# A change to a kernel

A Trainium2 kernel in Tile for eight cores. Each change is traced through the code before it is run; then its result is given, and at the end why.

## The inputs

From the reference program:

~~~python
D_MODEL = 2048
BATCH = 1
SEQ = 256
DEPTH = 1
GDN_HEAD_DIM = 128
GDN_HEADS = D_MODEL // GDN_HEAD_DIM
GDN_WIDTH = GDN_HEADS * GDN_HEAD_DIM
CONV_K = 4
CHUNK = 64
SWA_HEAD_DIM = 64
SWA_Q_HEADS = D_MODEL // SWA_HEAD_DIM
SWA_KV_HEADS = SWA_Q_HEADS // 8
SWA_Q_WIDTH = SWA_Q_HEADS * SWA_HEAD_DIM
SWA_KV_WIDTH = SWA_KV_HEADS * SWA_HEAD_DIM
WINDOW = 128
N_BRANCH = 2
D_FF = 4 * D_MODEL
PROJ_SIZES = (3 * GDN_WIDTH, GDN_WIDTH, GDN_HEADS, GDN_HEADS, SWA_Q_WIDTH, SWA_KV_WIDTH, SWA_KV_WIDTH, N_BRANCH * D_MODEL)
D_IN = 3 * GDN_WIDTH + GDN_WIDTH + 2 * GDN_HEADS + SWA_Q_WIDTH + 2 * SWA_KV_WIDTH + N_BRANCH * D_MODEL
NORM_EPS = 1e-6
kernel_name = "hybrid_gdn_swa_gated_parallel_trunk"
_drawn_inputs = setup_float32
def setup_float32(seed: int = 0) -> dict:
    key = jax.random.key(0)
    ks = jax.random.split(key, 16)
    f32 = jnp.float32
    nrm = lambda k, shape, scale: jax.random.normal(k, shape, f32) * scale
    dt = jnp.exp(jax.random.uniform(ks[5], (DEPTH, GDN_HEADS), f32, np.log(1e-3), np.log(1e-1)))
    return {
        "x": jax.random.normal(ks[0], (BATCH, SEQ, D_MODEL), f32),
        "norm1_g": 1.0 + nrm(ks[1], (DEPTH, D_MODEL), 0.02),
        "w_in": nrm(ks[2], (DEPTH, D_MODEL, D_IN), D_MODEL ** -0.5),
        "conv_w": nrm(ks[3], (DEPTH, CONV_K, 3 * GDN_WIDTH), CONV_K ** -0.5),
        "a_log": jnp.log(jax.random.uniform(ks[4], (DEPTH, GDN_HEADS), f32, 1.0, 16.0)),
        "dt_bias": dt + jnp.log(-jnp.expm1(-dt)),
        "gdn_norm_g": 1.0 + nrm(ks[6], (DEPTH, GDN_HEAD_DIM), 0.02),
        "attn_sinks": nrm(ks[7], (DEPTH, SWA_Q_HEADS), 0.5),
        "w_branch_gdn": nrm(ks[8], (DEPTH, GDN_WIDTH, D_MODEL), GDN_WIDTH ** -0.5),
        "w_branch_swa": nrm(ks[9], (DEPTH, SWA_Q_WIDTH, D_MODEL), SWA_Q_WIDTH ** -0.5),
        "w_out": nrm(ks[10], (DEPTH, D_MODEL, D_MODEL), D_MODEL ** -0.5),
        "norm2_g": 1.0 + nrm(ks[11], (DEPTH, D_MODEL), 0.02),
        "w_ff_up": nrm(ks[12], (DEPTH, D_MODEL, D_FF), D_MODEL ** -0.5),
        "w_ff_down": nrm(ks[13], (DEPTH, D_FF, D_MODEL), D_FF ** -0.5),
        "final_norm_g": 1.0 + nrm(ks[14], (D_MODEL,), 0.02),
    }
def setup_float32(seed=0):
    import zlib
    import numpy as np
    out = dict(_drawn_inputs(seed))
    spreads = {}
    factors = {'norm1_g': 4.347,
     'gdn_norm_g': 8.0,
     'attn_sinks': 142.203,
     'norm2_g': 12.745,
     'final_norm_g': 21.416}
    for name, (base, spread) in spreads.items():
        noise = np.random.default_rng([zlib.crc32(name.encode()), seed]).standard_normal(out[name].shape)
        drawn = base * np.exp(spread * noise) if base else spread * noise
        out[name] = jnp.asarray(drawn.astype(out[name].dtype))
    for name, factor in factors.items():
        out[name] = (out[name] * factor).astype(out[name].dtype)
    return out
def setup_inputs():
    return {k: jnp.asarray(v).astype(jnp.bfloat16) for k, v in setup_float32(0).items()}
~~~

## The kernel

This version passes the check below. Parts that the changes do not touch are left out, as marked.

~~~python
import numpy as np
import concourse.bass as bass
from concourse import mybir
BF = mybir.dt.bfloat16
F32 = mybir.dt.float32
ACT = mybir.ActivationFunctionType
OP = mybir.AluOpType
AX = mybir.AxisListType
ALL8 = ("core_a", "core_b", "hbm")
EPS = 1e-6
def input_shard_spec():
    return {
# ... lines 13 to 22 left out
    }
def _constants():
    i = np.arange(128)
    r, c = i[:, None], i[None, :]
# ... lines 27 to 43 stand in the diff
    out = outs[0]
    V, S, T, G, SP = nc.vector, nc.scalar, nc.tensor, nc.gpsimd, nc.sync
    np_f32, np_bf, np_sl = _constants()
    cf_d = nc.inline_tensor(np_f32, name="c_f32")
    cb_d = nc.inline_tensor(np_bf.astype(mybir.dt.np(BF)), name="c_bf16")
# ... lines 49 to 51 left out
    with ctx:
        cp = ctx.enter_context(tc.tile_pool(name="const", bufs=1))
        wp = ctx.enter_context(tc.tile_pool(name="weights", bufs=1))
        ep = ctx.enter_context(tc.tile_pool(name="gathered", bufs=1))
        pp = ctx.enter_context(tc.tile_pool(name="psum", bufs=1, space=bass.MemoryType.PSUM))
        def big(name, dt=F32):
# ... lines 58 to 69 stand in the diff
        ev_q = ep.tile([128, 8, 2], BF, name="ev_q")
        R_PIECES = [(0, 0, 4), (1, 0, 2), (1, 2, 1), (1, 3, 1)]
        F_PIECES = [(0, 0, 4), (1, 0, 3), (1, 3, 1)]
        ev_r = [ev_s[0][:]]
# ... lines 74 to 80 stand in the diff
            tc.collective(replica_groups=[list(range(8))], shared_outs=shared, sems=16)
        )
        sems = iter(cc.sems)
        A2A = "R p S f -> S p R f"
        def gather(dst, src, rearrange=None):
            sem = next(sems)
            inc = cc.remote_dma_broadcast_einops(
                dst, src, remote_sem=sem, repeat=None if rearrange else "R p f -> S p R f", rearrange=rearrange
            )
            cc.wait_inc(sem, inc, acquire=[dst])
# ... lines 91 to 97 stand in the diff
        early = ExitStack()
        wk = early.enter_context(tc.tile_pool(name="early", bufs=1))
        x = ins["x"]
        xs = [wk.tile([128, 2048], BF, name=f"xs{i}", tag=f"X{i}") for i in range(2)]
        for i in range(2):
            SP.dma_start(out=xs[i][:], in_=x[0, i * 128 : (i + 1) * 128, :])
        pid = SP.partition_id()
        pidv = V.partition_id()
        col = pid * 256
        cb = cp.tile([128, 6, 128], BF, name="cb")
        S.dma_start(out=cb[:, 0, :], in_=cb_d[:, 0:128])
        rows = cp.tile([42, 128], BF, name="rows")
        S.dma_start(out=rows[24:40, :], in_=ins["norm1_g"][0, :].rearrange("(k p) -> k p", p=128))
        S.dma_start(out=rows[40:42, :], in_=ins["norm2_g"][0, :].rearrange("(k p) -> k p", p=128))
        ident, onesb = cb[:, 0, :], cb[:, 1, :]
        cw = ins["conv_w"]
        w_in = ins["w_in"]
        for s in range(3):
            SP.dma_start(
                out=rows[s * 8 : (s + 1) * 8, :],
                in_=cw[0, :, bass.ds(col + s * 2048, 256)].rearrange("j (h p) -> j h p", p=128),
            )
        def load_cols(t, c0, start, width, parts=1):
            n = 16 // parts
            for i in range(parts):
                SP.dma_start(
                    out=t[:, i * n : (i + 1) * n, c0 : c0 + width],
                    in_=w_in[0, i * n * 128 : (i + 1) * n * 128, start if isinstance(start, slice) else bass.ds(start, width)].rearrange(
                        "(k p) c -> p k c", p=128
                    ),
                )
        def load_in(name, start, tag, parts=2):
            t = wp.tile([128, 16, 256], BF, name=name, tag=tag)
            load_cols(t, 0, start, 256, parts)
            return t
        bc = cp.tile([128, 8], BF, name="bc")
        w_ba = wp.tile([128, 16, 32], BF, name="w_ba")
        load_cols(w_ba, 0, slice(8192, 8224), 32)
        w_k = load_in("w_k", col + 2048, "W0", 4)
# ... lines 137 to 156 stand in the diff
        w_z = load_in("w_z", col + 6144, "W3")
        gnb = cp.tile([128, 128], BF, name="gnb")
        SP.dma_start(out=gnb[:], in_=ins["gdn_norm_g"][0:1, :].to_broadcast([128, 128]))
        w_gs = load_in("w_gs", col + 12832, "W5")
        w_gg = load_in("w_gg", col + 10784, "W6")
        def load_sq(name, key, tag):
            t = wp.tile([128, 16, 256], BF, name=name, tag=tag)
# ... lines 164 to 170 left out
        xm = ep.tile([128, 2, 256], BF, name="xm")
        SP.dma_start(out=xm[:], in_=x[0, :, bass.ds(col, 256)].rearrange("(i p) c -> p i c", p=128))
        w_bg = load_sq("w_bg", "w_branch_gdn", "W8")
        w_o = load_sq("w_o", "w_out", "W9")
        gfb = cp.tile([128, 256], BF, name="gfb")
        SP.dma_start(out=gfb[:], in_=ins["final_norm_g"][:].unsqueeze(0).to_broadcast([128, 256]))
        w_u = []
        for i in range(4):
            t = wp.tile([128, 4, 1024], BF, name=f"w_u{i}", tag=f"W{(0, 1, 2, 4)[i]}")
# ... lines 180 to 185 left out
            w_u.append(t)
        w_d = []
        for n in range(4):
            t = wp.tile([128, 2, 2048], BF, name=f"w_d{n}", tag=f"W{(3, 5, 6, 7)[n]}")
            for j in range(2):
                r0 = (2 * n + j) * 128
# ... lines 192 to 233 stand in the diff
                for k in range(16):
                    T.matmul(
                        p[:, m * 256 : (m + 1) * 256],
                        w[:, k, m * 128 : (m + 1) * 128],
                        hT[:, k, :],
                        start=(k == 0),
                        stop=(k == 15),
                    )
            return p
        vba = side("vba")
        for i in range(2):
            for k in range(16):
                T.matmul(
                    vba[:, i * 32 : (i + 1) * 32], hT[:, k, i * 128 : (i + 1) * 128], w_ba[:, k, :], start=(k == 0), stop=(k == 15)
# ... lines 248 to 250 left out
        beta = wk.tile([128, 4], F32, name="beta")
        S.activation(beta[:].rearrange("p (i h) -> p i h", i=2), ba[:, :, 0, :], ACT.Tanh, scale=0.5)
        uu = wk.tile([128, 4], F32, name="uu")
        u3 = uu[:].rearrange("p (i h) -> p i h", i=2)
        V.tensor_tensor(u3, ba[:, :, 1, :], bc[:, 2:4].unsqueeze(1).broadcast_to([128, 2, 2]), OP.add)
        nabs = wk.tile([128, 4], F32, name="nabs")
        V.scalar_tensor_tensor(nabs[:], uu[:], -1.0, uu[:], OP.mult, OP.min)
        S.activation(nabs[:], nabs[:], ACT.Exp)
        ea = wk.tile([128, 2], F32, name="ea")
        S.activation(ea[:], bc[:, 0:2], ACT.Exp)
        lb = cp.tile([128, 1], F32, name="lb")
        G.memset(lb[:], 1.0)
        S.activation(nabs[:], nabs[:], ACT.Ln, bias=lb[:])
        V.tensor_scalar(beta[:], beta[:], 0.5, 0.5, OP.mult, OP.add)
        V.scalar_tensor_tensor(uu[:], uu[:], 0.0, nabs[:], OP.max, OP.add)
        gg = wk.tile([128, 4], F32, name="gg")
        V.scalar_tensor_tensor(
            gg[:].rearrange("p (i h) -> p i h", i=2), u3, -1.0, ea[:].unsqueeze(1).broadcast_to([128, 2, 2]), OP.mult, OP.mult
        )
        ggb = wk.tile([128, 4, 128], F32, name="ggb", tag="ggb")
        V.tensor_copy(ggb[:], gg[:].unsqueeze(2).broadcast_to([128, 4, 128]))
        decp = side("decp")
        T.matmul(decp[:, 0:4], upper, gg[:], start=True, stop=True)
        dec = wk.tile([128, 4], F32, name="dec")
        V.tensor_copy(dec[:], decp[:, 0:4])
# ... lines 276 to 307 stand in the diff
                    d = 3 - j
                    V.scalar_tensor_tensor(y[:, d:256], src[:, 0 : 256 - d], convw(s, h, j), y[:, d:256], OP.mult, OP.add)
                S.activation(th[:], y[:], ACT.Tanh, scale=0.5)
                V.scalar_tensor_tensor(sl[:, h, :], th[:], 1.0, y[:], OP.add, OP.mult)
# ... lines 312 to 321 stand in the diff
            return ps
        def at(t):
            return lambda h: t[:, h, :]
        def mm2(p, lhs, rhs):
            for h in range(2):
                T.matmul(p[:, h * 128 : (h + 1) * 128], lhs(h), rhs(h), start=True, stop=True)
            return p
        def mm2i(p, lhs, rhs):
            for h in range(2):
                T.matmul(p[:, h * 128 : (h + 1) * 128], ident, ident, start=True, stop=False)
                T.matmul(p[:, h * 128 : (h + 1) * 128], lhs(h), rhs(h), start=False, stop=True)
            return p
        def p2(p):
            return p[:, 0:256].rearrange("p (u i) -> p u i", u=2)
        def idr(h):
# ... lines 337 to 402 stand in the diff
                for h in range(2):
                    T.transpose(vtp[:, 256 + h * 128 : 384 + h * 128], kn[:, h, 0:128], ident)
                V.tensor_tensor(
                    kd[:],
                    vtp[:, 256:512].rearrange("p (u i) -> p u i", u=2),
                    kdc[:].unsqueeze(2).broadcast_to([128, 2, 128]),
                    OP.mult,
# ... lines 410 to 422 stand in the diff
        rb = wk.tile([128, 2, 128], BF, name="rb")
        for h in range(2):
# ... lines 425 to 433 stand in the diff
        for c in range(2):
            kq = mm2(side(f"kq{c}"), lambda h: unit(kn, 2 * c + h), lambda h: unit(qn, 2 * c + h))
            t = wk.tile([128, 2, 128], BF, name=f"PT{c}")
            V.tensor_tensor(t[:], p2(kq), gamT[:, 2 * c : 2 * c + 2, :], OP.mult)
            PT.append(t)
        qd = wk.tile([128, 2, 128], BF, name="qd")
        G.tensor_tensor(qd[:], qn[:, :, 128:256], ebc[:], OP.mult)
        pz = big("p_z")
        for i in range(2):
            for k in range(16):
# ... lines 444 to 457 stand in the diff
            rs = wk.tile([128, 2], F32, name=f"ors{i}")
            for h in range(2):
                S.activation(jk[:, h * 128 : (h + 1) * 128], po[:, h * 128 : (h + 1) * 128], ACT.Square, accum_out=rs[:, h : h + 1])
            V.scalar_tensor_tensor(rs[:], rs[:], 1.0 / 128, qe[:, 2 * i : 2 * i + 2], OP.mult, OP.add)
            G.tensor_tensor(rs[:], rs[:], mhalf[:, 0:2], OP.pow)
            og = wk.tile([128, 2, 128], BF, name=f"og{i}")
            for h in range(2):
# ... lines 465 to 507 stand in the diff
            sc = wk.tile([128, 4, n], F32, name=f"sc{blk}", tag="X1")
# ... lines 509 to 525 stand in the diff
            V.tensor_tensor(es[:], sinkf, mx[:], OP.subtract)
            S.activation(es[:], es[:], ACT.Exp)
# ... lines 528 to 534 stand in the diff
                V.tensor_scalar(P[:, h, :], P[:, h, :], rsum[:, h : h + 1], None, OP.mult)
            ptp = side("ptp", BF)
            for h in range(4):
                for kc in range(blk + 1):
                    o = (h * (blk + 1) + kc) * 128
                    T.transpose(ptp[:, o : o + 128], P[:, h, kc * 128 : (kc + 1) * 128], ident)
            pts = wk.tile([128, 4, blk + 1, 128], BF, name=f"pts{blk}", tag="pts")
            V.tensor_copy(pts[:].rearrange("p a b c -> p (a b c)"), ptp[:, 0 : 4 * n])
            po = side("po")
            for pr in range(2):
                steps = [(pos, kc) for pos in range(2) for kc in range(blk + 1)]
# ... lines 546 to 552 stand in the diff
                    )
            send = wk.tile([128, 256], BF, name=f"send_s{blk}")
# ... lines 555 to 564 stand in the diff
            for i in range(2):
                T.transpose(xtp[:, m * 256 + i * 128 : m * 256 + (i + 1) * 128], xm[:, i, m * 128 : (m + 1) * 128], ident)
        xT = ep.tile([128, 2, 256], F32, name="xT")
        V.tensor_copy(xT[:].rearrange("p a t -> p (a t)"), xtp[:, 0:512])
        g2 = colv[:, 40:42]
        g2h = cp.tile([128, 2], F32, name="g2h")
        V.tensor_scalar(g2h[:], g2, 0.5, None, OP.mult)
        xTg = ep.tile([128, 2, 256], F32, name="xTg")
        for m in range(2):
            V.tensor_scalar(xTg[:, m, :], xT[:, m, :], g2[:, m : m + 1], None, OP.mult)
        def wide(w, src, name):
            p = big(name)
            for m in range(2):
                for k in range(16):
                    T.matmul(
                        p[:, m * 128 : (m + 1) * 128],
                        w[:, k, m * 128 : (m + 1) * 128],
                        src[:, k // 2, (k % 2) * 128 : (k % 2 + 1) * 128],
                        start=(k == 0),
# ... lines 584 to 597 stand in the diff
            V.scalar_tensor_tensor(m2[:], tgg[:, :, t], 1.0, p2(pyg), OP.add, OP.mult)
# ... lines 599 to 607 stand in the diff
        sqs = []
        for i in range(2):
            t = slice(i * 128, (i + 1) * 128)
            po = wide(w_o, ev_m[i], "p_o")
            xg = wk.tile([128, 2, 128], BF, name=f"xg{i}")
            for m in range(2):
                V.scalar_tensor_tensor(
                    xg[:, m, :], po[:, m * 128 : (m + 1) * 128], g2h[:, m : m + 1], xTg[:, m, t], OP.mult, OP.add
                )
            gather(ev_x[i][:], xg[:].rearrange("p a b -> p (a b)"))
            V.scalar_tensor_tensor(x1[:, :, t], p2(po), 0.5, xT[:, :, t], OP.mult, OP.add)
            sq = wk.tile([128, 2, 128], BF, name=f"xsq{i}")
            S.activation(sq[:], x1[:, :, t], ACT.Square)
            sqs.append(sq)
        def stats():
            ps = side("pss")
            for i in range(2):
                for m in range(2):
                    T.matmul(ps[:, i : i + 1], sqs[i][:, m, :], onesb[:, 0:1], start=(m == 0), stop=(m == 1))
            V.tensor_copy(ssp[:], ps[:, 0:2])
            gather(ev_q[:], ssp[:])
            x1p = side("x1p")
            for i in range(2):
                for m in range(2):
                    T.transpose(x1p[:, i * 256 + m * 128 : i * 256 + (m + 1) * 128], x1[:, m, i * 128 : (i + 1) * 128], identf)
            S.copy(x1t[:].rearrange("p a t -> p (a t)"), x1p[:])
            V.tensor_reduce(rr[:], ev_q[:].rearrange("p r i -> p i r"), AX.X, OP.add)
            V.tensor_scalar(rr[:], rr[:], 1.0 / 2048, EPS, OP.mult, OP.add)
            V.reciprocal(rr[:], rr[:])
        x1t = wk.tile([128, 2, 256], F32, name="x1t")
        rr = wk.tile([128, 2], F32, name="rr")
        aT = wk.tile([128, 2, 8, 128], BF, name="aT")
        for i in range(2):
            for f4 in range(2):
                pu = big("p_u")
                for f in range(4):
                    for k in range(16):
                        ff = f4 * 4 + f
                        T.matmul(
# ... lines 647 to 651 left out
                        )
                rl = wk.tile([128, 512], BF, name="rl", bufs=2)
                S.activation(rl[:], pu[:], ACT.Relu)
                V.tensor_tensor(aT[:, i, f4 * 4 : f4 * 4 + 4, :].rearrange("p f t -> p (f t)"), rl[:], rl[:], OP.mult)
# ... lines 656 to 678 stand in the diff
            i, q, n = R_PIECES[j]
            px = side("px")
            for r in range(8):
                T.matmul(px[:, 0 : n * 64], ident, ev_r[j][:, r, :], start=(r == 0), stop=(r == 7))
            c = slice(q * 64, (q + n) * 64)
            V.tensor_tensor(x2[:, i, c], px[:, 0 : n * 64], x1t[:, i, c], OP.add)
        def send(j):
            i, q, n = F_PIECES[j]
            c = slice(q * 64, (q + n) * 64)
            jk = wk.tile([128, n * 64], F32, name=f"jk{j}")
            V.scalar_tensor_tensor(
                jk[:], x2[:, i, c], 1.0, x2[:, i, c], OP.mult, OP.mult, accum_out=sf[j][:, n * 64 : n * 64 + 1]
            )
            V.tensor_tensor(sf[j][:, 0 : n * 64], x2[:, i, c], gfb[:, c], OP.mult)
            gather(ev_f[j], sf[j][:])
        def store(i, js):
            fs = wk.tile([128, len(js)], F32, name=f"fs{i}")
            for a, j in enumerate(js):
                V.tensor_reduce(fs[:, a : a + 1], ev_f[j][:, :, F_PIECES[j][2] * 64], AX.X, OP.add)
                V.tensor_scalar(
                    fs[:, a : a + 1], fs[:, a : a + 1], 1.0 / 2048, EPS if a == 0 else fs[:, 0:1], OP.mult, OP.add
                )
            rs = wk.tile([128, 1], F32, name=f"fr{i}")
            G.tensor_tensor(rs[:], fs[:, len(js) - 1 : len(js)], mhalf[:, 0:1], OP.pow)
# ... lines 703 to 710 stand in the diff
        down(1, 0)
        down(1, 1)
        reduce(0)
# ... lines 714 to 723 left out
~~~

## The check

Each version is built for the chip and then run in the instruction-level simulator with its race detector on. The run must end, and the outputs must be finite and agree with the reference within bounds. A version can fail by a data race, a semaphore race, a deadlock, NaN or inf, wrong values, a read of memory that it has not written, or a refusal by the build. The simulator fills memory that was never written with NaN and refuses most reads of bytes that still belong to an earlier tile. Tile gives a tile its slot at its first write; tiles of one tag take their slots in the order in which the code first writes them, while other ready work may be reordered; a deadlock over slots is found when the kernel is built.

## Change 1, to the kernel above

~~~diff
--- before.py
+++ after.py
@@ -27,17 +27,16 @@
     ident = (r == c).astype(np.float32)
     ones = np.ones((128, 128), np.float32)
     mask_t = np.where(r <= c, 0.0, -1e30).astype(np.float32)
-    mask_a = np.where(r > c, 0.0, -1e30).astype(np.float32)
     upper = (r <= c).astype(np.float32)
     def off(big, small):
-        return ((r // big == c // big) & (r // small > c // small)).astype(np.float32)
+        return ((r // big == c // big) & (r // small < c // small)).astype(np.float32)
     s = np.arange(256)[None, :]
     dist = 128 + r - s
     dist = np.where((dist >= 0) & (dist < 128), dist, 1e30).astype(np.float32)
-    f32s = np.concatenate([mask_t, mask_a, upper, ident, dist], axis=1)
+    f32s = np.concatenate([mask_t, upper, ident, dist], axis=1)
     bf16s = np.concatenate([ident, ones, off(2, 1), off(8, 2), off(32, 8), off(128, 32)], axis=1)
     h = np.arange(1, 33, dtype=np.float32)
-    slopes = (-(2.0 ** (-8.0 * h / 32.0))).astype(np.float32).reshape(8, 4)
+    slopes = (-8.0 * (2.0 ** (-8.0 * h / 32.0))).astype(np.float32).reshape(8, 4)
     return f32s, bf16s, slopes
 def kernel(tc, ins, outs):
     nc = tc.nc
@@ -58,12 +57,10 @@
             return pp.tile([128, 512], dt, name=name, tag="pj", bufs=2)
         def side(name, dt=F32):
             return pp.tile([128, 512 if dt == F32 else 1024], dt, name=name, tag="sw", bufs=2)
-        def duo(name, c, dt=F32):
-            return pp.tile([128, 512 if dt == F32 else 1024], dt, name=name, tag=f"gd{c}", bufs=2)
-        mhalf = cp.tile([128, 2], F32, name="mhalf")
-        G.memset(mhalf[:], -0.5)
+        def duo(name, c, ab=0, dt=F32):
+            return pp.tile([128, 512 if dt == F32 else 1024], dt, name=name, tag=f"g{ab}{c}", bufs=1)
         ev_s = [ep.tile([128, 8, 256], BF, name=f"ev_s{i}") for i in range(2)]
-        ev_gf = [ep.tile([128, 2064], BF, name=f"ev_g{i}") for i in range(2)]
+        ev_gf = [ep.tile([128, 2080], BF, name=f"ev_g{i}") for i in range(2)]
         ev_g = [t[:, 0:2048].rearrange("p (r f) -> p r f", r=8) for t in ev_gf]
         ev_m = [ep.tile([128, 8, 256], BF, name=f"ev_m{i}") for i in range(2)]
         ev_x = [ep.tile([128, 8, 256], BF, name=f"ev_x{i}") for i in range(2)]
@@ -74,7 +71,7 @@
         flat = ev_s[1][:].rearrange("p r f -> p (r f)")
         for a, b in ((0, 1024), (1024, 1536), (1536, 2048)):
             ev_r.append(flat[:, a:b].rearrange("p (r f) -> p r f", r=8))
-        ev_f = [ev_gf[0][:, 0:2056], ev_gf[1][:, 0:1544], ev_gf[1][:, 1544:2064]]
+        ev_f = [ev_gf[0][:, 0:2064], ev_gf[1][:, 0:1552], ev_gf[1][:, 1552:2080]]
         ev_f = [t.rearrange("p (r f) -> p r f", r=8) for t in ev_f]
         shared = [t[:] for t in [*ev_s, *ev_gf, *ev_m, *ev_x, ev_q]]
         cc = ctx.enter_context(
@@ -91,7 +88,9 @@
         mhalf = cp.tile([128, 4], F32, name="mhalf")
         warm = cp.tile([128, 512], BF, name="warm")
         V.memset(warm[:], 0.0)
+        phalf = cp.tile([128, 4], F32, name="phalf")
         G.memset(mhalf[:], -0.5)
+        G.memset(phalf[:], 0.5)
         wps = side("warmp")
         for _ in range(18):
             T.matmul(wps[:], warm[:, 0:128], warm[:], start=True, stop=True)
@@ -137,20 +136,17 @@
         SP.dma_start(out=bc[:, 0:2], in_=ins["a_log"][0:1, :].to_broadcast([128, 2]))
         SP.dma_start(out=bc[:, 2:4], in_=ins["dt_bias"][0:1, :].to_broadcast([128, 2]))
         SP.dma_start(out=cb[:, 1:6, :].rearrange("p a b -> p (a b)"), in_=cb_d[:, 128:768])
-        cf = cp.tile([128, 6, 128], F32, name="cf")
+        cf = cp.tile([128, 5, 128], F32, name="cf")
         SP.dma_start(out=cf[:].rearrange("p a b -> p (a b)"), in_=cf_d[:, :])
-        mask_t, mask_a, upper, identf = (cf[:, a, :] for a in range(4))
-        dist = cf[:, 4:6, :].rearrange("p a b -> p (a b)")
+        mask_t, upper, identf = (cf[:, a, :] for a in range(3))
+        dist = cf[:, 3:5, :].rearrange("p a b -> p (a b)")
+        half = pid // 2
+        w_kv = wp.tile([128, 16, 128], BF, name="w_kv")
+        load_cols(w_kv, 0, half * 64 + 10272, 64)
+        load_cols(w_kv, 64, half * 64 + 10528, 64)
+        w_qs = load_in("w_qs", col + 8224, "W4")
+        w_v = load_in("w_v", col + 4096, "W2")
         w_q = load_in("w_q", col, "W1")
-        w_v = load_in("w_v", col + 4096, "W2")
-        half = pid // 2
-        w_kk = wp.tile([128, 16, 128], BF, name="w_kk")
-        load_cols(w_kk, 0, half * 64 + 10272, 64)
-        w_vs = wp.tile([128, 16, 128], BF, name="w_vs")
-        load_cols(w_vs, 0, half * 64 + 10528, 64)
-        G.tensor_copy(w_kk[:, :, 64:128], w_kk[:, :, 0:64])
-        G.memset(w_vs[:, :, 64:128], 0.0)
-        w_qs = load_in("w_qs", col + 8224, "W4")
         SP.dma_start(out=bc[:, 4:8], in_=ins["attn_sinks"][0:1, :].to_broadcast([128, 4]))
         slopes = cp.tile([128, 4], F32, name="slopes")
         SP.dma_start(out=slopes[:], in_=sl_d[bass.ds(pid, 1), :].to_broadcast([128, 4]))
@@ -192,42 +188,57 @@
                 SP.dma_start(out=t[:, j, :], in_=ins["w_ff_down"][0, r0 : r0 + 128, :])
             w_d.append(t)
         hT = wk.tile([128, 16, 256], BF, name="hT")
-        junk = wk.tile([128, 2, 1024], BF, name="junk", tag="Z")
+        junk = wk.tile([128, 2048], BF, name="junk", tag="Z")
         ssq = wk.tile([128, 2, 2], F32, name="ssq")
         rst = wk.tile([128, 2], F32, name="rst")
-        for i in range(2):
-            S.activation(junk[:, 0, :], xs[i][:, 0:1024], ACT.Square, accum_out=ssq[:, i, 0:1])
+        colv = cp.tile([128, 42], F32, name="colv")
+        def convw(s, h, j):
+            k = s * 8 + j * 2 + h
+            return colv[:, k : k + 1]
+        def squares(i, n):
+            S.activation(junk[:, 0:n], xs[i][:, 0:n], ACT.Square, accum_out=ssq[:, i, 0:1])
             V.scalar_tensor_tensor(
-                junk[:, 1, :], xs[i][:, 1024:2048], 1.0, xs[i][:, 1024:2048], OP.mult, OP.mult, accum_out=ssq[:, i, 1:2]
+                junk[:, n:2048], xs[i][:, n:2048], 1.0, xs[i][:, n:2048], OP.mult, OP.mult, accum_out=ssq[:, i, 1:2]
             )
+        def rstd(i):
             V.tensor_tensor(rst[:, i : i + 1], ssq[:, i, 0:1], ssq[:, i, 1:2], OP.add)
             V.tensor_scalar(rst[:, i : i + 1], rst[:, i : i + 1], 1.0 / 2048, EPS, OP.mult, OP.add)
             G.tensor_tensor(rst[:, i : i + 1], rst[:, i : i + 1], mhalf[:, 0:1], OP.pow)
+        def scale(i):
             V.tensor_scalar(xs[i][:], xs[i][:], rst[:, i : i + 1], None, OP.mult)
-        rt_p = side("rt_p", BF)
-        T.transpose(rt_p[:, 0:42], rows[:], ident[0:42, 0:42])
-        colv = cp.tile([128, 42], F32, name="colv")
-        V.tensor_copy(colv[:], rt_p[:, 0:42])
-        def convw(s, h, j):
-            k = s * 8 + j * 2 + h
-            return colv[:, k : k + 1]
-        for k4 in range(4):
-            tp = pp.tile([128, 1024], BF, name="tp", tag="pj", bufs=2)
-            for i in range(2):
-                for kk in range(4):
-                    k = k4 * 4 + kk
-                    T.transpose(tp[:, kk * 256 + i * 128 : kk * 256 + (i + 1) * 128], xs[i][:, k * 128 : (k + 1) * 128], ident)
-            if k4 % 2 == 0:
-                V.tensor_tensor(
-                    hT[:, k4 * 4 : k4 * 4 + 4, :],
-                    tp[:].rearrange("p (k t) -> p k t", k=4),
-                    colv[:, 24 + k4 * 4 : 28 + k4 * 4].unsqueeze(2).broadcast_to([128, 4, 256]),
-                    OP.mult,
-                )
-            else:
-                for kk in range(4):
-                    k = k4 * 4 + kk
-                    S.activation(hT[:, k, :], tp[:, kk * 256 : (kk + 1) * 256], ACT.Copy, scale=colv[:, 24 + k : 25 + k])
+        def transposes(i):
+            tps = []
+            for kh in range(2):
+                tp = duo("tp", i, kh, BF)
+                for kk in range(8):
+                    k = kh * 8 + kk
+                    T.transpose(tp[:, kk * 128 : (kk + 1) * 128], xs[i][:, k * 128 : (k + 1) * 128], ident)
+                tps.append(tp)
+            return tps
+        def evacuate(i, tps):
+            t = slice(i * 128, (i + 1) * 128)
+            V.tensor_tensor(
+                hT[:, 0:8, t],
+                tps[0][:].rearrange("p (k t) -> p k t", k=8),
+                colv[:, 24:32].unsqueeze(2).broadcast_to([128, 8, 128]),
+                OP.mult,
+            )
+            for kk in range(8):
+                k = 8 + kk
+                S.activation(hT[:, k, t], tps[1][:, kk * 128 : (kk + 1) * 128], ACT.Copy, scale=colv[:, 24 + k : 25 + k])
+        with tc.manual_schedule(engines={mybir.EngineType.DVE, mybir.EngineType.Activation}):
+            squares(0, 1024)
+            rstd(0)
+            squares(1, 1280)
+            scale(0)
+            rstd(1)
+            rt_p = side("rt_p", BF)
+            T.transpose(rt_p[:, 0:42], rows[:], ident[0:42, 0:42])
+            V.tensor_copy(colv[:], rt_p[:, 0:42])
+            tp0 = transposes(0)
+            scale(1)
+            evacuate(0, tp0)
+            evacuate(1, transposes(1))
         def proj(w, name, width=256):
             p = big(name)
             for m in range(width // 128):
@@ -276,32 +287,26 @@
         bd = side("bd")
         for u in range(4):
             T.matmul(bd[:, u * 128 : (u + 1) * 128], ggb[:, u, :], upper, start=True, stop=True)
-        gamA = wk.tile([128, 4, 128], F32, name="gamA")
         gamT = wk.tile([128, 4, 128], F32, name="gamT")
         for c in range(2):
             for u in (2 * c, 2 * c + 1):
                 V.scalar_tensor_tensor(
-                    gamA[:, u, :], bd[:, u * 128 : (u + 1) * 128], dec[:, u : u + 1], mask_a, OP.subtract, OP.subtract, reverse1=True
-                )
-            S.activation(gamA[:, 2 * c : 2 * c + 2, :], gamA[:, 2 * c : 2 * c + 2, :], ACT.Exp)
+                    gamT[:, u, :], bd[:, u * 128 : (u + 1) * 128], dec[:, u : u + 1], mask_t, OP.subtract, OP.add
+                )
+            S.activation(gamT[:, 2 * c : 2 * c + 2, :], gamT[:, 2 * c : 2 * c + 2, :], ACT.Exp)
         kdc = wk.tile([128, 2], F32, name="kdc")
         V.tensor_tensor(kdc[:], bd[:, 0:256].rearrange("p (u j) -> p u j", u=2)[:, :, 127], dec[:, 0:2], OP.subtract)
         S.activation(kdc[:], kdc[:], ACT.Exp)
         nbe = wk.tile([128, 2], F32, name="nbe")
         S.activation(nbe[:], dec[:, 2:4], ACT.Exp)
+        V.tensor_scalar(nbe[:], nbe[:], -1.0, None, OP.mult)
         ebc = wk.tile([128, 2, 128], F32, name="ebc")
         S.activation(ebc[:].rearrange("p u i -> p (u i)"), bd[:, 256:512], ACT.Exp)
-        for c in range(2):
-            for u in (2 * c, 2 * c + 1):
-                V.scalar_tensor_tensor(
-                    gamT[:, u, :], bd[:, u * 128 : (u + 1) * 128], dec[:, u : u + 1], mask_t, OP.subtract, OP.add
-                )
-            S.activation(gamT[:, 2 * c : 2 * c + 2, :], gamT[:, 2 * c : 2 * c + 2, :], ACT.Exp)
         def conv_silu(p, s, name):
             sl = wk.tile([128, 2, 256], BF, name=f"sl_{name}")
             for h in range(2):
                 y = wk.tile([128, 256], F32, name=f"y_{name}{h}", tag="y", bufs=4)
-                th = wk.tile([128, 256], BF, name=f"th_{name}{h}", tag="th", bufs=4)
+                th = wk.tile([128, 256], F32, name=f"th_{name}{h}", tag="th", bufs=4)
                 src = p[:, h * 256 : (h + 1) * 256]
                 S.activation(y[:], src, ACT.Copy, scale=convw(s, h, 3))
                 for j in (2, 1, 0):
@@ -312,10 +317,10 @@
             return sl
         def unit(t, u):
             return t[:, u % 2, (u // 2) * 128 : (u // 2 + 1) * 128]
-        def sumsq(sl, name):
+        def sumsq(sl, name, E):
             sq = wk.tile([128, 2, 256], BF, name=f"sq_{name}", tag="sq")
             for h in range(2):
-                V.tensor_tensor(sq[:, h, :], sl[:, h, :], sl[:, h, :], OP.mult)
+                E.tensor_tensor(sq[:, h, :], sl[:, h, :], sl[:, h, :], OP.mult)
             ps = side(f"ss_{name}")
             for u in range(4):
                 T.matmul(ps[:, u : u + 1], unit(sq, u), onesb[:, 0:1], start=True, stop=True)
@@ -337,66 +342,76 @@
             return ident
         idb = ident.unsqueeze(1).broadcast_to([128, 2, 128])
         kn = conv_silu(proj(w_k, "p_k"), 1, "k")
-        ssk = sumsq(kn, "k")
-        sk4 = wk.tile([128, 4], F32, name="sk4")
-        V.tensor_scalar(sk4[:], ssk[:, 0:4], 4 * EPS, None, OP.add)
-        nrb = wk.tile([128, 4], F32, name="nrb")
-        V.reciprocal(nrb[:], sk4[:])
-        V.scalar_tensor_tensor(nrb[:], nrb[:], -1.0, beta[:], OP.mult, OP.mult)
-        V.tensor_tensor(nbe[:], nbe[:], nrb[:, 2:4], OP.mult)
+        pkv = big("p_kv")
+        for i in range(2):
+            for k in range(16):
+                T.matmul(
+                    pkv[:, i * 128 : (i + 1) * 128], hT[:, k, i * 128 : (i + 1) * 128], w_kv[:, k, :], start=(k == 0), stop=(k == 15)
+                )
+        kvz = wk.tile([128, 2, 2, 2, 128], BF, name="kvz")
+        G.memset(kvz[:], 0.0)
+        for pos in range(2):
+            V.tensor_copy(
+                kvz[:, :, :, pos, pos * 64 : pos * 64 + 64], pkv[:, 0:256].rearrange("p (i s f) -> p i s f", i=2, s=2)
+            )
+        pqs = proj(w_qs, "p_qs")
+        qs = wk.tile([128, 2, 256], BF, name="qs")
+        S.copy(qs[:].rearrange("p a t -> p (a t)"), pqs[:])
+        ssk = sumsq(kn, "k", V)
+        sk = wk.tile([128, 4], F32, name="sk")
+        V.tensor_scalar(sk[:], ssk[:, 0:4], 0.25, EPS, OP.mult, OP.add)
+        pb = wk.tile([128, 4], F32, name="pb")
+        nb = wk.tile([128, 4], F32, name="nb")
+        V.reciprocal(pb[:], sk[:])
+        V.scalar_tensor_tensor(nb[:], pb[:], -0.25, beta[:], OP.mult, OP.mult)
+        V.scalar_tensor_tensor(pb[:], pb[:], 0.25, beta[:], OP.mult, OP.mult)
         def inverse(c):
             gp = mm2(duo("gp", c), lambda h: unit(kn, 2 * c + h), lambda h: unit(kn, 2 * c + h))
             A = wk.tile([128, 2, 128], BF, name=f"A{c}")
             for h in range(2):
                 u = 2 * c + h
                 V.scalar_tensor_tensor(
-                    A[:, h, :], gp[:, h * 128 : (h + 1) * 128], nrb[:, u : u + 1], gamA[:, u, :], OP.mult, OP.mult
-                )
-            N = []
+                    A[:, h, :], gp[:, h * 128 : (h + 1) * 128], nb[:, u : u + 1], gamT[:, u, :], OP.mult, OP.mult
+                )
+            U = []
             for lv in range(4):
-                n = wk.tile([128, 2, 128], BF, name=f"N{c}{lv}")
+                n = wk.tile([128, 2, 128], BF, name=f"U{c}{lv}")
                 E = V if lv < 2 else G
                 E.tensor_tensor(n[:], A[:], cb[:, 2 + lv, :].unsqueeze(1).broadcast_to([128, 2, 128]), OP.mult)
-                N.append(n)
+                U.append(n)
             def sb(name):
-                return wk.tile([128, 2, 128], BF, name=f"{name}{c}", tag=f"{name}{c}", bufs=2 if name[0] == "D" else 1)
-            pt = duo("pt", c)
-            mm2i(pt, at(N[0]), idr)
-            D = sb("D")
-            V.tensor_tensor(D[:], idb, N[0][:], OP.add)
-            DT = sb("DT")
-            S.copy(DT[:], p2(pt))
+                return wk.tile([128, 2, 128], BF, name=f"{name}{c}", tag=f"{name}{c}", bufs=2 if name in "PQ" else 1)
+            pt = mm2i(duo("pt", c, 1), at(U[0]), idr)
+            P = sb("P")
+            V.tensor_tensor(P[:], idb, U[0][:], OP.add)
+            Q = sb("Q")
+            S.copy(Q[:], p2(pt))
             for lv in range(1, 4):
-                pmm = duo("pmm", c)
-                pm = mm2(pmm[:, 0:256], at(DT), at(N[lv]))
-                pmt = mm2(pmm[:, 256:512], at(N[lv]), at(DT))
+                pmt = mm2(duo("pmt", c, 1), at(U[lv]), at(Q))
+                pm = mm2(duo("pm", c, 0), at(Q), at(U[lv]))
                 M, MT = sb("M"), sb("MT")
+                V.tensor_copy(MT[:], p2(pmt))
                 S.copy(M[:], p2(pm))
-                V.tensor_copy(MT[:], p2(pmt))
-                piw = duo("piw", c)
-                pi = piw[:, 0:256]
-                mm2i(pi, at(M), at(MT))
-                pw = mm2(piw[:, 256:512], at(MT), at(D))
+                pw = mm2(duo("pw", c, 1), at(MT), at(P))
+                pi = mm2i(duo("pi", c, 0), at(M), at(MT))
                 I2, W = sb("I2"), sb("W")
+                V.tensor_tensor(W[:], P[:], p2(pw), OP.add)
                 S.copy(I2[:], p2(pi))
-                V.tensor_tensor(W[:], D[:], p2(pw), OP.add)
-                pdd = duo("pdd", c)
-                pdt = mm2(pdd[:, 0:256], at(W), at(I2))
-                DT = sb("DT")
-                V.tensor_copy(DT[:], p2(pdt))
                 if lv < 3:
-                    pd = mm2(pdd[:, 256:512], at(I2), at(W))
-                    D = sb("D")
-                    S.copy(D[:], p2(pd))
-            return DT
-        TT = [inverse(0)]
+                    pq = mm2(duo("pq", c, 1), at(W), at(I2))
+                    Q = sb("Q")
+                    V.tensor_copy(Q[:], p2(pq))
+                pn = mm2(duo("pn", c, 0), at(I2), at(W))
+                P = sb("P")
+                S.copy(P[:], p2(pn))
+            return P
+        PP = [inverse(0)]
         vs = conv_silu(proj(w_v, "p_v"), 2, "v")
-        rkb = wk.tile([128, 4], F32, name="rkb")
-        G.tensor_tensor(rkb[:], sk4[:], mhalf[:], OP.pow)
-        V.scalar_tensor_tensor(rkb[:], rkb[:], 0.5, beta[:], OP.mult, OP.mult)
+        kl = wk.tile([128, 4], F32, name="kl")
+        G.tensor_tensor(kl[:], sk[:], phalf[:], OP.pow)
         vb, kd = [], wk.tile([128, 2, 128], BF, name="kd")
         for c in range(2):
-            vtp = duo("vtp", c, BF)
+            vtp = duo("vtp", c, 1, BF)
             for h in range(2):
                 T.transpose(vtp[:, h * 128 : (h + 1) * 128], unit(vs, 2 * c + h), ident)
             if c == 0:
@@ -410,13 +425,13 @@
                 )
             t = wk.tile([128, 2, 128], BF, name=f"vb{c}")
             V.tensor_tensor(
-                t[:], p2(vtp), rkb[:, 2 * c : 2 * c + 2].unsqueeze(2).broadcast_to([128, 2, 128]), OP.mult
+                t[:], p2(vtp), kl[:, 2 * c : 2 * c + 2].unsqueeze(2).broadcast_to([128, 2, 128]), OP.mult
             )
             vb.append(t)
-        pva = mm2(duo("pva", 0), at(TT[0]), at(vb[0]))
+        pva = mm2(duo("pva", 0), at(PP[0]), at(vb[0]))
         vna = wk.tile([128, 2, 128], BF, name="vna")
-        S.copy(vna[:], p2(pva))
-        pst = mm2(duo("pst", 0), at(kd), at(vna))
+        V.tensor_tensor(vna[:], p2(pva), pb[:, 0:2].unsqueeze(2).broadcast_to([128, 2, 128]), OP.mult)
+        pst = mm2(duo("pst", 0, 1), at(kd), at(vna))
         st = wk.tile([128, 2, 128], BF, name="st")
         V.tensor_copy(st[:], p2(pst))
         pks = mm2(duo("pks", 0), lambda h: kn[:, h, 128:256], at(st))
@@ -425,9 +440,9 @@
             V.scalar_tensor_tensor(
                 rb[:, h, :], pks[:, h * 128 : (h + 1) * 128], nbe[:, h : h + 1], vb[1][:, h, :], OP.mult, OP.add
             )
-        TT.append(inverse(1))
+        PP.append(inverse(1))
         qn = conv_silu(proj(w_q, "p_q"), 0, "q")
-        ssqq = sumsq(qn, "q")
+        ssqq = sumsq(qn, "q", G)
         qe = wk.tile([128, 4], F32, name="qe")
         V.tensor_scalar(qe[:], ssqq[:, 0:4], 128 * EPS, 512 * EPS * EPS, OP.mult, OP.add)
         PT = []
@@ -444,14 +459,14 @@
                 T.matmul(
                     pz[:, i * 256 : (i + 1) * 256], hT[:, k, i * 128 : (i + 1) * 128], w_z[:, k, :], start=(k == 0), stop=(k == 15)
                 )
-        thz = wk.tile([128, 512], BF, name="thz")
-        S.activation(thz[:], pz[:], ACT.Tanh, scale=0.5)
+        thz = wk.tile([128, 4, 128], F32, name="thz")
+        S.activation(thz[:].rearrange("p a t -> p (a t)"), pz[:], ACT.Tanh, scale=0.5)
         zsg = wk.tile([128, 2, 4, 128], F32, name="zsg", tag="Z")
         zs, zg = zsg[:, 0], zsg[:, 1]
-        V.scalar_tensor_tensor(
-            zs, pz[:].rearrange("p (u i) -> p u i", u=4), 0.5, gnb[:].unsqueeze(1).broadcast_to([128, 4, 128]), OP.mult, OP.mult
-        )
-        V.scalar_tensor_tensor(zg.rearrange("p h t -> p (h t)"), thz[:], 1.0, zs.rearrange("p h t -> p (h t)"), OP.add, OP.mult)
+        S.activation(zs.rearrange("p a t -> p (a t)"), pz[:], ACT.Copy, scale=0.5)
+        G.tensor_tensor(zs, zs, gnb[:].unsqueeze(1).broadcast_to([128, 4, 128]), OP.mult)
+        G.tensor_tensor(zg, zs, thz[:], OP.mult)
+        G.tensor_tensor(zg, zg, zs, OP.add)
         ojk = wk.tile([128, 2, 256], F32, name="ojk", tag="ggb")
         def finish(po, i):
             jk = ojk[:, i, :]
@@ -465,43 +480,28 @@
                 V.scalar_tensor_tensor(
                     og[:, h, :], po[:, h * 128 : (h + 1) * 128], rs[:, h : h + 1], zg[:, i * 2 + h, :], OP.mult, OP.mult
                 )
-            pt = duo("ogt", i, BF)
+            pt = duo("ogt", i, 1, BF)
             for h in range(2):
                 T.transpose(pt[:, h * 128 : (h + 1) * 128], og[:, h, :], ident)
             send = wk.tile([128, 256], BF, name=f"send_g{i}")
             V.tensor_copy(send[:], pt[:, 0:256])
             gather(ev_g[i], send[:])
         finish(mm2(duo("poa", 0), at(PT[0]), at(vna)), 0)
-        pvb = mm2(duo("pvb", 1), at(TT[1]), at(rb))
+        pvb = mm2(duo("pvb", 1), at(PP[1]), at(rb))
         vnb = wk.tile([128, 2, 128], BF, name="vnb")
-        S.copy(vnb[:], p2(pvb))
+        V.tensor_tensor(vnb[:], p2(pvb), pb[:, 2:4].unsqueeze(2).broadcast_to([128, 2, 128]), OP.mult)
         pob = duo("pob", 1)
         for h in range(2):
             o = pob[:, h * 128 : (h + 1) * 128]
             T.matmul(o, qd[:, h, :], st[:, h, :], start=True, stop=False)
             T.matmul(o, PT[1][:, h, :], vnb[:, h, :], start=False, stop=True)
         finish(pob, 1)
-        pvs = big("p_vs")
-        for i in range(2):
-            for k in range(16):
-                T.matmul(
-                    pvs[:, i * 128 : (i + 1) * 128], hT[:, k, i * 128 : (i + 1) * 128], w_vs[:, k, :], start=(k == 0), stop=(k == 15)
-                )
-        vz = wk.tile([128, 2, 2, 128], BF, name="vz")
-        V.tensor_copy(vz[:, :, 0, :], p2(pvs))
-        G.memset(vz[:, :, 1, 0:64], 0.0)
-        V.tensor_copy(vz[:, :, 1, 64:128], p2(pvs)[:, :, 0:64])
+        kzp = side("kzp", BF)
+        for pos in range(2):
+            for i in range(2):
+                T.transpose(kzp[:, pos * 256 + i * 128 : pos * 256 + (i + 1) * 128], kvz[:, i, 0, pos, :], ident)
         kz = wk.tile([128, 2, 256], BF, name="kz")
-        G.memset(kz[:], 0.0)
-        pkk = proj(w_kk, "p_kk", 128)
-        V.tensor_copy(kz[0:64, 0, :], pkk[0:64, 0:256])
-        V.tensor_copy(kz[64:128, 1, :], pkk[64:128, 0:256])
-        pqs = proj(w_qs, "p_qs")
-        qs = wk.tile([128, 2, 256], BF, name="qs")
-        S.copy(qs[:].rearrange("p a t -> p (a t)"), pqs[:])
-        bias = wk.tile([128, 4, 256], F32, name="bias", tag="X0")
-        for h in range(4):
-            G.tensor_scalar(bias[:, h, :], dist, slopes[:, h : h + 1], None, OP.mult)
+        S.copy(kz[:].rearrange("p a t -> p (a t)"), kzp[:, 0:512])
         sinkf = bc[:, 4:8]
         for blk in range(2):
             n = 128 * (blk + 1)
@@ -509,17 +509,14 @@
             for pr in range(2):
                 ps = side("ps")
                 T.matmul(ps[:, 0 : 2 * n], qs[:, pr, blk * 128 : (blk + 1) * 128], kz[:, :, 0:n], start=True, stop=True)
-                V.scalar_tensor_tensor(
-                    sc[:, 2 * pr : 2 * pr + 2, :],
-                    ps[:, 0 : 2 * n].rearrange("p (a s) -> p a s", a=2),
-                    0.125,
-                    bias[:, 2 * pr : 2 * pr + 2, 256 - n : 256],
-                    OP.mult,
-                    OP.add,
-                )
+                for a in range(2):
+                    h = 2 * pr + a
+                    V.scalar_tensor_tensor(
+                        sc[:, h, :], dist[:, 256 - n : 256], slopes[:, h : h + 1], ps[:, a * n : (a + 1) * n], OP.mult, OP.add
+                    )
             mx = wk.tile([128, 4], F32, name=f"mx{blk}")
             V.tensor_reduce(mx[:], sc[:], AX.X, OP.max)
-            V.tensor_tensor(mx[:], mx[:], sinkf, OP.max)
+            V.scalar_tensor_tensor(mx[:], mx[:], 0.125, sinkf, OP.mult, OP.max)
             nm = wk.tile([128, 4], F32, name=f"nm{blk}")
             V.tensor_scalar(nm[:], mx[:], -1.0, None, OP.mult)
             es = wk.tile([128, 4], F32, name=f"es{blk}")
@@ -528,7 +525,7 @@
             P = wk.tile([128, 4, n], BF, name=f"P{blk}", tag="P")
             rsum = wk.tile([128, 4], F32, name=f"rsum{blk}")
             for h in range(4):
-                S.activation(P[:, h, :], sc[:, h, :], ACT.Exp, bias=nm[:, h : h + 1], accum_out=rsum[:, h : h + 1])
+                S.activation(P[:, h, :], sc[:, h, :], ACT.Exp, scale=0.125, bias=nm[:, h : h + 1], accum_out=rsum[:, h : h + 1])
             V.tensor_tensor(rsum[:], rsum[:], es[:], OP.add)
             V.reciprocal(rsum[:], rsum[:])
             for h in range(4):
@@ -546,7 +543,7 @@
                 for si, (pos, kc) in enumerate(steps):
                     T.matmul(
                         po[:, pr * 128 : (pr + 1) * 128],
-                        vz[:, kc, pos, :],
+                        kvz[:, kc, 1, pos, :],
                         pts[:, 2 * pr + pos, kc, :],
                         start=(si == 0),
                         stop=(si == len(steps) - 1),
@@ -555,10 +552,10 @@
             S.copy(send[:], po[:, 0:256])
             gather(ev_s[blk][:], send[:])
         pgs = proj(w_gs, "p_gs")
-        tgs = ep.tile([128, 2, 256], BF, name="tgs")
+        tgs = ep.tile([128, 2, 256], F32, name="tgs")
         S.activation(tgs[:].rearrange("p a t -> p (a t)"), pgs[:], ACT.Tanh, scale=0.5)
         pgg = proj(w_gg, "p_gg")
-        tgg = ep.tile([128, 2, 256], BF, name="tgg")
+        tgg = ep.tile([128, 2, 256], F32, name="tgg")
         S.activation(tgg[:].rearrange("p a t -> p (a t)"), pgg[:], ACT.Tanh, scale=0.5)
         xtp = side("xtp", BF)
         for m in range(2):
@@ -584,14 +581,13 @@
                         stop=(k == 15),
                     )
             return p
-        m1 = []
-        for i in range(2):
+        m1 = {}
+        def y_swa(i):
             t = slice(i * 128, (i + 1) * 128)
             pys = wide(w_bs, ev_s[i], "p_ys")
-            m = ep.tile([128, 2, 128], F32, name=f"m1{i}")
-            V.scalar_tensor_tensor(m[:], tgs[:, :, t], 1.0, p2(pys), OP.add, OP.mult)
-            m1.append(m)
-        for i in range(2):
+            m1[i] = ep.tile([128, 2, 128], F32, name=f"m1{i}")
+            V.scalar_tensor_tensor(m1[i][:], tgs[:, :, t], 1.0, p2(pys), OP.add, OP.mult)
+        def y_gdn(i):
             t = slice(i * 128, (i + 1) * 128)
             pyg = wide(w_bg, ev_g[i], "p_yg")
             m2 = ep.tile([128, 2, 128], F32, name=f"m2{i}")
@@ -599,9 +595,13 @@
             ms = ep.tile([128, 2, 128], BF, name=f"ms{i}")
             V.tensor_tensor(ms[:], m1[i][:], m2[:], OP.add)
             gather(ev_m[i][:], ms[:].rearrange("p a b -> p (a b)"))
+        y_swa(0)
         early.close()
         wk = ctx.enter_context(tc.tile_pool(name="late", bufs=1, reuse_waits="tile"))
         man = ctx.enter_context(tc.manual_schedule(engines={mybir.EngineType.PE}))
+        y_gdn(0)
+        y_swa(1)
+        y_gdn(1)
         x1 = wk.tile([128, 2, 256], F32, name="x1")
         ssp = wk.tile([128, 2], BF, name="ssp")
         pss = []
@@ -656,23 +656,19 @@
                 if i == 0 and f4 == 1:
                     stats()
         parts = [wk.tile([128, 8, n * 64], BF, name=f"part{j}") for j, (i, q, n) in enumerate(R_PIECES)]
-        sf = [wk.tile([128, n * 64 + 1], BF, name=f"sf{j}") for j, (i, q, n) in enumerate(F_PIECES)]
+        sf = [wk.tile([128, n * 64 + 2], BF, name=f"sf{j}") for j, (i, q, n) in enumerate(F_PIECES)]
         x2 = wk.tile([128, 2, 256], F32, name="x2")
         def down(i, q):
-            pd = big("p_d")
+            pds = [big("p_da"), big("p_db")] if q % 2 == 0 else [duo("p_da", 0), duo("p_db", 1)]
             for k in range(8):
-                T.matmul(
-                    pd[:],
-                    aT[:, i, k, :],
-                    w_d[k // 2][:, k % 2, :].rearrange("p (r q c) -> p q r c", r=8, q=4)[:, q],
-                    start=(k == 0),
-                    stop=(k == 7),
-                )
+                rhs = w_d[k // 2][:, k % 2, :].rearrange("p (r q c) -> p q r c", r=8, q=4)[:, q]
+                for e in range(2):
+                    T.matmul(pds[e][:, 0:256], aT[:, i, k, :], rhs[:, 4 * e : 4 * e + 4, :], start=(k == 0), stop=(k == 7))
             j = [j for j, (a, q0, n) in enumerate(R_PIECES) if a == i and q0 <= q < q0 + n][0]
             dst = parts[j][:, :, (q - R_PIECES[j][1]) * 64 : (q - R_PIECES[j][1] + 1) * 64]
-            src = pd[:].rearrange("p (r c) -> p r c", r=8)
-            V.tensor_scalar(dst[:, 0:4, :], src[:, 0:4, :], rr[:, i : i + 1], None, OP.mult)
-            S.activation(dst[:, 4:8, :], src[:, 4:8, :], ACT.Copy, scale=rr[:, i : i + 1])
+            src = [pd[:, 0:256].rearrange("p (r c) -> p r c", r=4) for pd in pds]
+            V.tensor_scalar(dst[:, 0:4, :], src[0], rr[:, i : i + 1], None, OP.mult)
+            S.activation(dst[:, 4:8, :], src[1], ACT.Copy, scale=rr[:, i : i + 1])
             if q == R_PIECES[j][1] + R_PIECES[j][2] - 1:
                 gather(ev_r[j], parts[j][:], A2A)
         def reduce(j):
@@ -703,8 +699,10 @@
             ot = wk.tile([128, 8, 256], BF, name=f"ot{i}")
             for j in js:
                 _, q, n = F_PIECES[j]
-                V.tensor_scalar(ot[:, 0:5, q * 64 : (q + n) * 64], ev_f[j][:, 0:5, 0 : n * 64], rs[:], None, OP.mult)
-                S.activation(ot[:, 5:8, q * 64 : (q + n) * 64], ev_f[j][:, 5:8, 0 : n * 64], ACT.Copy, scale=rs[:])
+                a = 8 if i == 0 else 6
+                V.tensor_scalar(ot[:, 0:a, q * 64 : (q + n) * 64], ev_f[j][:, 0:a, 0 : n * 64], rs[:], None, OP.mult)
+                if a < 8:
+                    S.activation(ot[:, a:8, q * 64 : (q + n) * 64], ev_f[j][:, a:8, 0 : n * 64], ACT.Copy, scale=rs[:])
             SP.dma_start(out=out[0, i * 128 : (i + 1) * 128, :], in_=ot[:].rearrange("p r f -> p (r f)"))
         for q in range(4):
             down(0, q)
~~~

### Trace

1. The hunks in order, without judgement.
- Constants: `mask_a` goes, `off` becomes upper triangular, slopes gain a factor of 8, and `cf` shrinks from 6 to 5 blocks.
- `duo`: tags `g{ab}{c}`, one buffer each. The first `mhalf` goes. `ev_gf` grows to 2080 columns and the `ev_f` views to 2064, 1552 and 528.
- `phalf` is new. Loads are reordered, and `w_kv` replaces `w_kk` and `w_vs`.
- Norm: `squares`, `rstd`, `scale`, `transposes` and `evacuate` under a manual DVE/ACT schedule.
- Gates: `gamA` goes, `nbe` is negated, `th` is F32, and `sumsq` takes an engine.
- `pkv`, `kvz` and `qs` move early. `inverse` is rewritten with `U`, `P`, `Q`; `kl`, `pb`, `nb` are new.
- `zs` and `zg` move to ACT and GpSimd. `kz` comes from transposes. The score bias is fused.
- `tgs` and `tgg` become F32. `y_swa` and `y_gdn` are reordered.
- `sf` becomes `n * 64 + 2` wide. `down` uses two banks. The `store` split changes.

2. Constants. The `cf` columns are 128 + 128 + 128 + 256 = 640 = 5*128. `mask_t, upper, identf` are blocks 0 to 2 and `dist` is blocks 3:5. This agrees. `mhalf` is still made, with 4 columns and a memset, before its readers. `phalf` has its memset beside it.

3. PSUM slots. `pj` has 2, `sw` has 2, and `g00, g10, g01, g11` have 1 each: 8 banks of 2 KiB, exactly the Trainium skill's PSUM size. Both [128,512] F32 and [128,1024] BF fill one bank.

4. Norm. `squares(0,1024)` writes `junk[:,0:1024]` on ACT and 1024:2048 on DVE. `squares(1,1280)` on ACT then overlaps DVE's earlier columns 1024:1280; these are writes to one tile, which Tile orders. Could the manual order close a cycle? DVE runs squares 0, the rstd 0 sums, squares 1, then scale 0, which waits for GpSimd's pow. That pow waits only for DVE work already passed and for GpSimd's own memset of `mhalf`. `rt_p` needs `rows` and `ident`, which come from DMAs. `evacuate(0)` needs transposes in g00 and g10, `evacuate(1)` in g01 and g11. No cycle. DVE reads `tps[0]` and ACT reads `tps[1]`, in separate banks. Columns kk=0..7 go to hT 0:8 with colv 24:32 and to hT 8:16 with colv 32:40, so all 16 k are written.

5. Inverse algebra. Is the transposed form the same operator? `A[p,i] = nb_p * (k_p.k_i) * exp(dec_i - dec_p)`, and the `off` masks at 2/1, 8/2, 32/8 and 128/32 cover the strict upper triangle once. The diagonal left by `mask_t` is masked out. With D the diagonal of `pb`, K the decayed strictly lower products and T the inverse, the former form is (I+DK)^-1 D and the new one is D(I+KD)^-1; these are equal.
For the first level P = I+U0, and Q = I+U0^T through `mm2i`. At lv=1, `pmt` = U^T Q = (PU)^T, `pm` = Q^T U = PU, `W` = P+MP, `I2` = (I+M²)^T, `pn` = (I+M²)(I+M)P, and `pq` is its transpose. Four blocks per level give M^4 = 0, so this is exact. At lv=3 only P is needed, and `at(PP)` as stationary gives P^T.

6. Scales. `sk` = ss/4 + EPS, so `pb` = beta/(ss+4EPS), equal to the old magnitude. `kl` = sqrt(sk), and pb*kl = 0.5*beta/sqrt(ss+4EPS), the old `rkb`. For chunk 1, pb*(vb - exp(dec)*pks) matches the old `rb` once `vnb` is scaled. GpSimd pow with `phalf` has SBUF operands only.

7. Slots in `inverse`. g1c is taken in turn by pt, pmt, pw, pq, and g0c by gp, pm, pi, pn. Each next holder waits on a read by DVE or ACT that depends on the earlier holder alone: pmt needs Q, the read of pt; pw needs MT, the read of pmt; pi needs M and MT. P and Q have 2 buffers (`name in "PQ"`). This closes without a deadlock.

8. Attention. `pkv` is [token, k|v] per i, and `kvz[:, i, s, pos, pos*64:+64]` receives [128,2,2,64] on both sides after the memset. `kzp` transposes give rows 0:64 for pos 0 and 64:128 for pos 1, zeros elsewhere, so `kz` is as before. `kvz[:, kc, 1, pos, :]` equals the old `vz`. Scores: dist*(-8 slope) + qk, then a factor 0.125 in both the max and Exp. Masked entries stay finite in fp32 and give 0. Each score `scalar_tensor_tensor` has one PSUM input, `ps`.

9. `zs` is read from `pz` by ACT; GpSimd then reads `zs`, `gnb`, `thz`, all in SBUF. zg = zs*thz + zs, the old product. `sumsq(qn,"q",G)` squares SBUF tiles. Legal.

10. Branch order. `y_swa(0)`, `y_gdn(0)`, `y_swa(1)`, `y_gdn(1)` each write `m1[i]` before `ms`. The `gather` order stays ev_m0, ev_m1, so each semaphore keeps its pairing. All cores follow one order. No cycle appears.

11. `down`. Even q takes both `pj` slots, odd q takes g00 and g01. e=0 covers r 0:4 and e=1 covers r 4:8, 256 columns each; the groups open together lie in different banks. DVE reads one and ACT the other. For i=0, `store` gives a = 8, so DVE takes all eight; for i=1 it splits 6 and 2. Full coverage.

12. `sf`. Widths: 4*64+2 = 258, 3*64+2 = 194, 64+2 = 66. Times 8 these are 2064, 1552 and 528, matching the `ev_f` views. Who writes the columns? `send` is outside the diff: `V.tensor_tensor(sf[j][:, 0 : n * 64], ...)` writes 0 to n*64-1, and `accum_out=sf[j][:, n * 64 : n * 64 + 1]` writes column n*64. For j=0 that is 0..256; column 257 has no writer. For j=1 it is column 193, for j=2 column 65.
Is that column read? `gather(ev_f[j], sf[j][:])` sends the whole tile, all 258 columns. No memset of `sf` is printed. The omitted tail lines 714 to 723 lie in no hunk, and in the passing version `sf` was only n*64+1 wide, fully written.

13. What lies there? `sf` is in pool `late`, opened after `early.close()`, so its bytes may be an early tile's space, or never touched. The first case is a read of bytes still belonging to an earlier tile, the second a read of NaN fill. `reuse_waits="tile"` supplies ordering and writes nothing. Does the value reach the output? `store` reads columns 0 to n*64 only, so the arithmetic stays clean. The fault is the DMA's source read itself.

14. Weighing. The norm, inverse, attention and down changes agree by hand. The one fault is certain on every schedule: the first `send` broadcasts a last column of `sf[0]` that nothing writes. The forecast is a refused read of unwritten or stale bytes at that gather. The remaining doubt is whether a padding column that is only copied is examined.

Verdict before the run: it reads memory that it has not written, or goes out of bounds (chance of passing: 14 in 100).

### Result

The version read memory that it had not written, or went out of bounds.

~~~text
concourse.bass_interp.WorkerFailure: Worker process crashed during simulation: 1 (exit code 1), 2 (exit code 1), 3 (exit code 1), 4 (exit code 1), 5 (exit code 1), 6 (exit code 1), 7 (exit code 1), 8 (exit code 1)
Worker 1 raised RuntimeError: Attempt to read data for sbuf tensor sf0_1716 (id: 202) accessed memory that's potentially conflicting with
- ojk_951 (line 470, id: 149)
(The other workers' errors are in this exception's `raised`, and on stderr.)
~~~

## Trying a fix

Steps 12 and 13 found it. `sf0_1716` is `sf[0]`, 258 columns wide, whose column 257 no line writes; the gather reads it and meets bytes left by `ojk_951`. The repair writes the pad column in `send`, which also covers `sf[1]` and `sf[2]`.

~~~diff
--- before.py
+++ after.py
@@ -683,4 +683,5 @@
             c = slice(q * 64, (q + n) * 64)
             jk = wk.tile([128, n * 64], F32, name=f"jk{j}")
+            V.memset(sf[j][:, n * 64 + 1 : n * 64 + 2], 0.0)
             V.scalar_tensor_tensor(
                 jk[:], x2[:, i, c], 1.0, x2[:, i, c], OP.mult, OP.mult, accum_out=sf[j][:, n * 64 : n * 64 + 1]
~~~

The memset completes the three sources at columns 257, 193 and 65, and as an ordinary write it makes Tile wait for `ojk` before the tile's bytes are taken. The widths 258, 194 and 66 still match the `ev_f` views, and no tile is added. `store` never reads the pad. What remains is a later fault that the stopped run hid, in the last stores or in the final comparison of values. Chance of passing: 87 in 100.

The patched version passed the check.

The run confirms that the column without a writer was the fault and that no later one stood behind it in the check; the patched version was not run on a chip. The patch cures the fault: the broadcast now sends only written columns. It gives up no part of the change and adds three one-column memsets on the Vector engine, one in each `send`. No hunk was tested alone.

## Why change 1 failed

The rule comes from the code and the message: in a broadcast that only copies, as `gather`'s do here, a sender reads every column of the tile it broadcasts, so every column must have been written. In the passing kernel the width `n * 64 + 1` protected these lines: the `gfb` product and the accumulator output filled the tile, and no column was left over.

On a chip the stale bytes would only travel into the padding column of `ev_f`. `store` reads 0 to n*64-1 and n*64, never n*64+1, so by the code the output is unaffected; not run on a chip. Only the checker objects.

The trace in hindsight. The forecast was right. Steps 12 and 13 decided it, and they hold: the widths, the columns without a writer and the whole-tile read by `gather` all recount.

The word "alone" in step 7 is too strong: `V.tensor_tensor(W[:], P[:], p2(pw), OP.add)`, the read of `pw`, also needs `P`, which after the first level is the read of `pn` in the other slot. This `P` comes from the level before, so no cycle follows.

The result settles two doubts. Of step 13's two cases, the bytes belonged to an earlier tile. The doubt of step 14 is closed, since a padding column that is only copied is examined. Step 12 rested on the left-out tail for the absence of another writer; the pass of the patched version, which adds only that write, agrees with it.

To carry over. When a change pads a tile that is sent whole, list the columns its writers cover against the new width. In a broadcast that only copies, a pad column that is sent but that no consumer uses must still be written before the send.
